# A change to a kernel

A Trainium2 kernel in raw Bass. Each change is traced through the code before it is run; then its result is given, and at the end why.

## The inputs

From the reference program:

~~~python
D_MODEL = 1024
BATCH = 1
SEQ = 256
DEPTH = 1
GRID_W = 64
CTX_LEN = 256
MLA_HEADS = 8
MLA_NOPE = 64
MLA_ROPE = 32
MLA_QK = MLA_NOPE + MLA_ROPE
MLA_V = 64
Q_LORA = 384
KV_LORA = 256
NA_HEADS = 8
NA_DIM = 64
NA_WIN_H = 8
NA_WIN_W = 16
MIX_WIDTH = MLA_HEADS * MLA_V + NA_HEADS * NA_DIM
Q_COLS = Q_LORA + NA_HEADS * NA_DIM
KV_COLS = KV_LORA + MLA_ROPE + 2 * NA_HEADS * NA_DIM
N_GROUPS = 4
EXPERTS_PER_GROUP = 4
N_EXPERTS = N_GROUPS * EXPERTS_PER_GROUP
TOP_K_IN_GROUP = 2
D_EXPERT = 512
Q_BLOCK = 128
ROPE_THETA = 10000.0
NORM_EPS = 1e-6
MASK_VALUE = -1e30
CHUNK = 64
D_MIX = D_MODEL
HEAD_DIM = 64
N_HEADS_A = 8
N_HEADS_B = 8
D_A = N_HEADS_A * HEAD_DIM
D_B = N_HEADS_B * HEAD_DIM
SG_BLOCK = 128
D_FF = 2816
CONV_W = 3
EPS = 1e-6
D_IN = 2 * D_A + 3 * D_B + N_HEADS_B
_drawn_inputs = setup_inputs
def setup_inputs(seed=0):
    out = dict(first_inputs(seed))
    for name, value in second_inputs(seed + 1).items():
        if name != "x":
            out[name + "_2"] = value
    return out
def setup_inputs(seed=0):
    import zlib
    import numpy as np
    out = dict(_drawn_inputs(seed))
    spreads = {}
    factors = {'b_mod': 2.728,
     'norm_attn_g': 8.0,
     'norm_ffn_g': 4.956,
     'q_a_norm_g': 8.0,
     'kv_a_norm_g': 8.0,
     'na_rel_bias': 4.467,
     'b_router_group': 8.0,
     'b_router_expert': 8.0,
     'norm_mix_g_2': 3.508,
     'sg_ln_g_2': 7.938,
     'norm_ffn_g_2': 11.191,
     'b_conv_2': 22.955,
     'norm_final_g_2': 21.554,
     'sg_b_2': 3.254}
    for name, (base, spread) in spreads.items():
        noise = np.random.default_rng([zlib.crc32(name.encode()), seed]).standard_normal(out[name].shape)
        drawn = base * np.exp(spread * noise) if base else spread * noise
        out[name] = __import__('jax').numpy.asarray(drawn.astype(out[name].dtype))
    for name, factor in factors.items():
        out[name] = (out[name] * factor).astype(out[name].dtype)
    return out
~~~

## The kernel

This version passes the check below. Parts that the changes do not touch are left out, as marked.

~~~python
from contextlib import ExitStack
import concourse.bass as bass
from concourse import mybir
P = 128
T = 256
D = 1024
KD = D // P
NT = T // P
H = 8
HD = 64
QK = 96
NOPE, ROPE = 64, 32
QL, KVL = 384, 256
# ... lines 14 to 18 left out
EPS = 1e-6
# ... lines 20 to 25 left out
SLOTS = 6
SLOT = 4096
# ... lines 28 to 34 stand in the diff
L_IN2 = L_MOE + 3 * NE
L_OUT2 = L_IN2 + 5
L_UP = L_OUT2 + 2
N_UP = NP // 2
L_DOWN = L_UP + N_UP
N_DOWN = (NP + 3) // 4
# ... lines 41 to 47 stand in the diff
        return (3, 4, 5, 2, 3,  4, 5)[n - L_IN2]
    if n < L_DOWN:
        return 2 + (n - L_UP) % 2
    return (4, 5, 3, 2, 4, 5)[n - L_DOWN]
def last_in_slot(n):
    before = [m for m in range(n) if slot_of(m) == slot_of(n)]
    return before[-1] if before else None
def landed_count(n):
    first = L_IN2 if n >= L_IN2 else 0
    return 16 * sum(1 for m in range(first, n + 1) if slot_of(m) == slot_of(n))
def columns(widths):
    at, out = 0, {}
    for name, w in widths:
        out[name] = at
        at += w
    return out, at
VEC, NVEC = columns([("c", 16), ("b_mod", 48), ("g_attn", 8), ("g_ffn", 8), ("g_qa", 3), ("g_kva", 2),
# ... lines 65 to 83 stand in the diff
BANK2 = [0, 1, 2, 3, 5, 4, 0, 1, 4, 5, 0, 6, 4, 5, 6, 7, 6, 7, 6, 7]
SG_BANK = (2, 3)
# ... lines 86 to 89 left out
def chunks(prod, loads, narrow):
    out = []
    for n, (kind, i, _e) in enumerate(prod):
        if kind in narrow:
            first, cols = narrow[kind]
            out.append((loads[kind], 0, KD, first + i * cols, cols, n))
        elif kind in loads and i == 0:
# ... lines 97 to 99 left out
CHUNK1 = chunks(PROD, {"ql": L_QL, "kvl": L_KVL, "naq": L_NAQ, "nak": L_NAK, "nav": L_NAV},
# ... lines 101 to 112 left out
def copied(prod, n):
    e = prod[n][2]
    return e, sum(1 for p in prod[:n + 1] if p[2] == e)
# ... lines 116 to 126 left out
def block_pair_kernel(nc, xT_d, ctxT_d, vec_d, row_d, con_d, w_mod, w_in, w_uq, w_ukv, bias_d, w_out,
                      wr_d, w_gate, w_up, w_down, w_in2, wf_d, sgw_d, w_out2, w_up2, w_down2, gfin_d, out_d):
    with ExitStack() as ctx:
        def sb(name, shape):
            return ctx.enter_context(nc.sbuf_tensor(name, shape, F32))
        def sem(name):
            return ctx.enter_context(nc.semaphore(name))
        banks = [ctx.enter_context(nc.psum_tensor(f"banks{i}", [P, 2, 512], F32)) for i in range(4)]
        bank = [banks[i // 2][:, i % 2, :] for i in range(8)]
        with ExitStack() as first:
            def sb_first(name, shape):
                return first.enter_context(nc.sbuf_tensor(name, shape, F32))
            ring = sb_first("ring", [P, SLOTS, SLOT])
# ... lines 140 to 142 left out
            arena = sb_first("arena", [P, 9216])
        with ExitStack() as early:
            def sb_early(name, shape):
                return early.enter_context(nc.sbuf_tensor(name, shape, F32R))
# ... lines 147 to 150 left out
        def sb_r(name, shape):
            return ctx.enter_context(nc.sbuf_tensor(name, shape, F32R))
# ... lines 153 to 160 left out
        xT = sb("xT", [P, KD, T])
        att = sb("att", [P, 4, 512])
        con = sb("con", [P, NCON])
# ... lines 164 to 166 left out
        rstd = sb("rstd", [P, 512])
# ... lines 168 to 172 left out
        mod = sb("mod", [P, 48, 2])
        A1 = sb("A1", [P, KD, 2])
# ... lines 175 to 183 left out
        ctxT = osb[:, :, :].rearrange("p a (b t) -> p (a b) t", t=T)
        hT = arena[:, 0:4096].rearrange("p (k t) -> p k t", t=2 * T)
# ... lines 186 to 193 left out
        modp = mixT[:, :, :].rearrange("p a t -> p (a t)")
# ... lines 195 to 205 left out
        naq = arena[:, 4096:5120].rearrange("p (i t) -> p i t", t=T)
        nak = arena[:, 5120:7168].rearrange("p (i t) -> p i t", t=2 * T)
        nav = arena[:, 7168:9216].rearrange("p (j n) -> p j n", n=512)
# ... lines 209 to 221 left out
        kr = mixT[:, 4:6, :].rearrange("p a t -> p (a t)")
# ... lines 223 to 227 left out
        ident = con[:, CON["ident"]:CON["ident"] + P]
        tri = con[:, CON["tri"]:CON["tri"] + P]
        upper = con[:, CON["upper"]:CON["upper"] + P]
        upper_ones = con[:, CON["upper"]:CON["upper"] + 2 * P]
        ones = con[:, CON["ones"]:CON["ones"] + P]
        namask = con[:, CON["namask"]:CON["namask"] + 64]
        same, turn, rot = (con[:, CON[name]:CON[name] + P] for name in ("same", "turn", "rot"))
        cos, sin = (con[:, CON[name]:CON[name] + T] for name in ("cos", "sin"))
# ... lines 236 to 242 stand in the diff
            return big[:, 3072 + 512 * (h % 2):3584 + 512 * (h % 2)].rearrange("p (j t) -> p j t", t=T)
        def chunk_src(chunk, c):
            load, k, nk, col, cols, _ = chunk[c]
# ... lines 246 to 248 left out
        def chunk_part(part, chunk, c):
            _, _, nk, _, cols, _ = chunk[c]
# ... lines 251 to 256 left out
        def down_half_of(d, half):
            at = (2 * (d % 2) + half) * D
# ... lines 259 to 262 left out
        def v_(name, i, n=1):
            return vec[:, VEC[name] + i:VEC[name] + i + n]
# ... lines 265 to 267 left out
        mod_streamed, mod_copied, mod_picked = sem("mod_streamed"), sem("mod_copied"), sem("mod_picked")
        mod_first = sem("mod_first")
        in_x, in_ctx, in_vec, in_con, in_row = sem("in_x"), sem("in_ctx"), sem("in_vec"), sem("in_con"), sem("in_row")
# ... lines 271 to 277 stand in the diff
        normed = sem("normed")
        in_rest, inv2 = sem("in_rest"), sem("inv2")
        in_wf, f_part, f_copied = sem("in_wf"), sem("f_part"), sem("f_copied")
        spread, y_made = sem("spread"), sem("y_made")
        shifted, shifted_lo = sem("shifted"), sem("shifted_lo")
        chunk_hi, chunk_lo = [sem(f"chunk_hi{i}") for i in range(2)], [sem(f"chunk_lo{i}") for i in range(2)]
        strip_read = sem("strip_read")
        prod_ready, prod_a, prod_d = sem("prod_ready"), sem("prod_a"), sem("prod_d")
        lat_sq, lat_ss, lat_var, lat_std, lat_done = (sem("lat_sq"), sem("lat_ss"), sem("lat_var"),
                                                      sem("lat_std"), sem("lat_done"))
# ... lines 288 to 318 left out
        out_done = sem("out_done")
# ... lines 320 to 327 stand in the diff
                return chunk_lo[0], max(c for c in range(len(CHUNK1)) if CHUNK1[c][0] == n) + 1
            if n < L_MOD2:
                return prod_ready, product(PROD, *{L_UQ: ("uq", 3), L_UKV: ("vm", 3)}[n])
# ... lines 331 to 335 left out
                return chunk_lo[1], max(c for c in range(len(CHUNK2)) if CHUNK2[c][0] == n) + 1
# ... lines 337 to 342 stand in the diff
        def yacc(m):
# ... lines 344 to 351 left out
        NORM_STEP, SUMMED, NORMED, SQUARED = [0, 2, 3, 4], [0, None, 2, 3], [0, None, 16, 24], [None, None, 0, 8]
        TAIL = 4
# ... lines 354 to 359 stand in the diff
            def issue(n, src, cols=SLOT):
# ... lines 361 to 379 stand in the diff
            issue(L_NAV, *w_in_part("nav"))
            issue(L_UQ, w_uq, 3 * 768)
            issue(L_UKV, w_ukv, 2 * 1024)
# ... lines 383 to 386 left out
            def expert_loads(i, before=None):
                for j in range(6):
                    n = L_MOE + j
                    if before is None:
                        sp.wait_ge(*((proj_out, KD) if slot_of(n) < 3 else through(last_in_slot(n))))
                    else:
                        sp.wait_ge(used, before + (j + 1))
                    src = (w_gate, w_up, w_down)[j // 2][i * 2 + j % 2]
                    sp.dma_start(ring[:, slot_of(n), :], src).then_inc(landed[slot_of(n)], 16)
# ... lines 396 to 398 left out
            sp.wait_ge(turns_ready, 1)
# ... lines 400 to 404 left out
            for n in range(5):
                if n < 4:
                    sp.wait_ge(used, more * 48 + (43, 44, 45, 48)[n])
# ... lines 408 to 412 left out
            with sp.Fori(0, (N_UP - 1) // 2 - 1) as i:
                for e in range(2):
                    sp.wait_ge(wide_lo, i * 8 + (4 * e + 4))
                    sp.dma_start(ring[:, slot_of(L_UP + e), :], w_up2[i * 2 + (2 + e)]
                                 ).then_inc(landed2[slot_of(L_UP + e)], 16)
# ... lines 418 to 421 left out
            for q in range(NT):
                for half in range(2):
                    cols = slice(half * 512, (half + 1) * 512)
                    sp.wait_ge(row_out, 2 * q + half + 1)
                    sp.dma_start(out_d[q * P:(q + 1) * P, cols], outtok[:, q, cols]).then_inc(out_done, 16)
# ... lines 427 to 432 stand in the diff
            pool.wait_ge(kr_done, 1)
# ... lines 434 to 459 left out
            pool.wait_ge(prod2_a, copied(PROD2, at2("nck", 3))[1])
# ... lines 461 to 466 left out
            pool.dma_start(g_row, gfin_d.broadcast_to([P, D])).then_inc(in_gfin, 16)
        @block.scalar
        def _(act):
            steps = [0]
            def link(ins):
                steps[0] += 1
                ins.then_inc(astep, 1)
                act.wait_ge(astep, steps[0])
            act.dma_start(vec[:, :], vec_d).then_inc(in_vec, 16)
            act.dma_start(con[:, 0:CON_FIRST], con_d[:, 0:CON_FIRST]).then_inc(in_con, 16)
            act.wait_ge(in_vec, 16)
            act.wait_ge(mod_first, 2)
# ... lines 479 to 508 stand in the diff
                act.wait_ge(prod_ready, n + 1)
                scale = 1.0
                if kind == "ql":
# ... lines 512 to 525 left out
                elif kind == "kn":
                    nc.scalar.activation(kT[nope_rows(0), 2 * i, :], src[nope_rows(0), :], ACT.Copy)
                    dst, src = kT[nope_rows(1), 2 * i + 1, :], src[nope_rows(1), :]
# ... lines 529 to 539 stand in the diff
                    nc.scalar.activation(rq, rq, ACT.Sqrt).then_inc(lat_std, 1)
                    nc.scalar.activation(rkv, rkv, ACT.Sqrt).then_inc(lat_std, 1)
                for c in chunks_after(CHUNK1, n):
# ... lines 543 to 557 left out
            def pair_copies(s):
                q = PAIRS[s][2]
                for e in range(2):
# ... lines 561 to 563 left out
                    nc.scalar.activation(ptT1[:, e, :, q * P:(q + 1) * P],
                                         bank[4 + e].rearrange("p (j t) -> p j t", t=P), ACT.Copy).then_inc(A["pt"], 1)
            for s in range(LAST + 2):
# ... lines 567 to 574 left out
                if s == 13:
                    act.wait_ge(mod_streamed, N_MOD)
                    nc.scalar.activation(modp2, bank[7], ACT.Copy).then_inc(mod_copied, 1)
# ... lines 578 to 752 left out
            for k in range(KD):
                act.wait_ge(normed, NORMED[3] + k + 1)
                nc.scalar.activation(h2_hi[:, k, :], h2[:, k, :], ACT.Copy).then_inc(h2_hi_done, 1)
            for half in range(2):
                up_hi(1, half)
            def pair(i, j, first=False, last=False):
# ... lines 759 to 771 left out
                for g in range(2):
                    at = i * 4 + (j + 22 * g)
                    nc.scalar.activation(yconv[:, b, g, :], bank[j % 4][:, g * T:(g + 1) * T], ACT.Identity,
                                         bias=vec[:, bass.ds(at + VEC["b_conv"], 1)],
                                         scale=vec[:, bass.ds(at + (VEC["w_conv"] + 88), 1)]).then_inc(conv0, 1)
# ... lines 777 to 791 left out
            for q in range(NT):
# ... lines 793 to 797 left out
                nc.scalar.activation(rs[:, 4 + q:5 + q], rs[:, 4 + q:5 + q], ACT.Sqrt).then_inc(row_std, 1)
# ... lines 799 to 805 stand in the diff
                arrive(n)
                w = slot(n, KD)
                for k in range(KD):
                    g = 32 * (k % 4)
                    last = nc.tensor.matmul(bank[b][g:g + 32, :], cs[:, k, C_AT - row:C_AT - row + 32], w[:, k, :],
                                            start=(first and k < 4), stop=(final and k >= 4), skip_group_check=True)
                last.then_inc(mod_streamed, 1)
# ... lines 813 to 838 stand in the diff
                    pe.wait_ge(sa if e == "A" else sd, count)
            def latent_sums():
                pe.wait_ge(lat_sq, 1)
                for k in range(3):
                    last = nc.tensor.matmul(bank[4][:, 0:T], ones, attf[:, k * T:(k + 1) * T],
                                            start=(k == 0), stop=(k == 2))
                last.then_inc(lat_ss, 1)
                for k in range(2):
                    last = nc.tensor.matmul(bank[5][:, :], ones, attf[:, 768 + 512 * k:1280 + 512 * k],
# ... lines 848 to 860 stand in the diff
                                                start=(part is w_hi and x is x_hi and k == 0),
                                                stop=(x is x_lo and k == KD - 1))
                return last
# ... lines 864 to 875 left out
            def strip_product(stage, chunk, cs_, dst, x_hi, x_lo, release=None, ks=range(KD)):
                for k in ks:
                    c = cs_[k // 2]
                    if k % 2 == 0:
                        pe.wait_ge(chunk_hi[stage], c + 1)
                        pe.wait_ge(chunk_lo[stage], c + 1)
# ... lines 882 to 885 left out
                    last = nc.tensor.matmul(dst, x_lo[:, k, :], chunk_part(w_hi, chunk, c)[:, k % 2, :],
                                            start=False, stop=(k == KD - 1))
# ... lines 888 to 894 stand in the diff
                bank_free(PROD, n, prod_a, prod_d)
                dst = bank[n % 4]
                if kind in loads and i == 0:
                    arrive(loads[kind])
# ... lines 899 to 911 stand in the diff
                elif kind in ("uq", "ur"):
# ... lines 913 to 916 left out
                    at = (i if kind == "uq" else 4 + i) * P
# ... lines 918 to 925 left out
                elif kind == "vm":
                    w = ring[:, slot_of(L_UKV), 0:2048].rearrange("p (k n) -> p k n", k=2)
                    for k in range(2):
# ... lines 929 to 935 stand in the diff
                elif kind == "rotq":
                    pe.wait_ge(prod_a, copied(PROD, UQ_FIRST)[1])
                    pe.wait_ge(prod_d, copied(PROD, UQ_FIRST + 1)[1])
# ... lines 939 to 979 left out
            pe.wait_ge(prod_a, total(PROD, "A"))
            pe.wait_ge(prod_d, total(PROD, "D"))
# ... lines 982 to 1004 left out
            def pair_values(i):
# ... lines 1006 to 1009 left out
                for j in range(4):
                    for e in range(2):
                        last = nc.tensor.matmul(bank[6][HD * e:HD * (e + 1), 0:T],
                                                v[:, j, (2 * hp + e) * HD:(2 * hp + e + 1) * HD], ptT1[:, e, j, :],
                                                start=(j == 0), stop=(j == 3))
                last.then_inc(A["pv"], 1)
            def picks():
                pe.wait_ge(mod_copied, 5)
                for t in range(4):
                    last = nc.tensor.matmul(bank[7][:, 8 * t:8 * t + 8], modp2[:, t * P:(t + 1) * P], pick8,
                                            start=True, stop=True)
                last.then_inc(mod_picked, 1)
            def out_part(stage, chunk, c, m, ks):
                high, low = chunk_part(w_hi, chunk, c + m), chunk_part(w_lo, chunk, c + m)
# ... lines 1024 to 1029 left out
            def out_split(stage, c, m):
                pe.wait_ge(chunk_hi[stage], c + m + 1)
                pe.wait_ge(chunk_lo[stage], c + m + 1)
# ... lines 1033 to 1036 left out
            def turn_x(k):
                pe.wait_ge(resid, k + 1)
                for q in range(NT):
                    last = nc.tensor.matmul(xtok(q, k // 4)[:, (k % 4) * P:(k % 4 + 1) * P], xT[:, k, q * P:(q + 1) * P],
                                            ident, is_transpose=True, start=(k % 4 == 0), stop=(k % 4 == 3),
# ... lines 1042 to 1433 left out
        def _(dve):
            steps = [0]
            def link(ins):
                steps[0] += 1
                ins.then_inc(vstep, 1)
                dve.wait_ge(vstep, steps[0])
            V = nc.vector
            def bc(ap, axis, shape):
                return ap.unsqueeze(axis).broadcast_to(shape)
            def low_part(dst, src, high):
                return V.tensor_tensor(dst, src, high.bitcast(F32), ALU.subtract)
            def chunk_to_lo(stage, chunk, c):
                dve.wait_ge(chunk_hi[stage], c + 1)
                low_part(chunk_part(w_lo, chunk, c), chunk_src(chunk, c), chunk_part(w_hi, chunk, c)
                         ).then_inc(chunk_lo[stage], 1)
# ... lines 1449 to 1451 left out
            dve.wait_ge(in_vec, 16)
            V.tensor_tensor(g_sq[:, :, 1], v_("g_final", 0, 8), v_("g_final", 0, 8), ALU.mult).then_inc(mod_first, 1)
            V.scalar_tensor_tensor(g_both[:, :], v_("g_final", 0, 8), D ** 0.5, v_("g_mix2", 0, 8), ALU.mult, ALU.mult
                                   ).then_inc(mod_first, 1)
            dve.wait_ge(sumsq, SUMMED[0] + 1)
# ... lines 1457 to 1491 stand in the diff
                dve.wait_ge(prod_ready, n + 1)
                if kind == "ql":
# ... lines 1494 to 1496 left out
                elif kind == "kr":
                    link(V.tensor_copy(tiny[:, 14:16], bank[4][:, T:T + 2]))
                    for half in range(2):
                        at = slice(half * T, (half + 1) * T)
# ... lines 1501 to 1515 left out
                        ins = V.tensor_copy(kT[nope_rows(e), 2 * i + e, :], src[nope_rows(e), :])
# ... lines 1517 to 1522 stand in the diff
                    ins = V.tensor_tensor(rtmp[:, 0, :], src[:, 0:T], sin, ALU.mult)
                elif kind == "rotq":
                    ins = V.tensor_tensor(rtmp, src[:, :].rearrange("p (r t) -> p r t", t=T), bc(sin, 1, [P, 2, T]), ALU.mult)
                ins.then_inc(prod_d, 1)
                if kind == "rotk":
                    dve.wait_ge(prod_d, copied(PROD, n)[1])
                    V.tensor_tensor(kr[:, 0:T], kr[:, 0:T], rtmp[:, 0, :], ALU.add).then_inc(kr_done, 1)
                if kind == "rotq":
                    link(V.tensor_tensor(qr, qr, bc(cos, 1, [P, 2, T]), ALU.mult))
                    dve.wait_ge(prod_d, copied(PROD, n)[1])
                    for h in range(4):
# ... lines 1534 to 1539 stand in the diff
                    V.tensor_scalar(rkv, bank[5][:, :], 1.0 / KVL, EPS, ALU.mult, ALU.add).then_inc(lat_var, 1)
# ... lines 1541 to 1547 stand in the diff
                    for k in range(2):
                        V.scalar_tensor_tensor(kvlat[:, k, :], kvlat[:, k, :], v_("g_kva", k), rkv, ALU.mult, ALU.mult
# ... lines 1550 to 1565 left out
            def pair_scale(s):
# ... lines 1567 to 1570 left out
                for e in range(2):
                    at = att[:, 2 * (s % 2) + e, :]
                    V.tensor_scalar(at, at, rinv[:, u + e:u + e + 1], None, ALU.mult).then_inc(A["scaled"], 1)
            def pair_outputs(i):
                dve.wait_ge(A["pv"], i + 1)
                high, src = mix_hi[0][:, i, :], bank[6][:, 0:T]
                link(V.tensor_copy(high, src))
                low_part(mix_lo[0][:, i, :], src, high).then_inc(A["out"], 1)
            def rest_of_mod():
                dve.wait_ge(mod_picked, 5)
                link(V.tensor_tensor(mod[:, 16:48, 0].rearrange("p (c t) -> p t c", t=4),
                                     bank[7][:, 0:32].rearrange("p (t c) -> p t c", t=4),
                                     v_("b_mod", 16, 32).rearrange("p (c t) -> p t c", t=4), ALU.add))
                link(V.scalar_tensor_tensor(A2[:, :], mod[:, 32:40, 0], 1.0, v_("g_ffn", 0, 8), ALU.add, ALU.mult))
# ... lines 1585 to 1630 left out
            V.tensor_tensor(wr_x, wr[:, :, :], bc(A2[:, :], 2, [P, KD, 32]), ALU.mult).then_inc(wr_scaled, 1)
# ... lines 1632 to 1906 left out
            for q in range(NT):
# ... lines 1908 to 1913 left out
                for half in range(2):
                    cols = slice(half * 512, (half + 1) * 512)
                    V.scalar_tensor_tensor(outtok[:, q, cols], ytok(q, half)[:, :], rs[:, 4 + q:5 + q], g_row[:, cols],
                                           ALU.mult, ALU.mult).then_inc(row_out, 1)
def kernel(**inputs):
# ... lines 1919 to 1937 left out
    con = _np.zeros((P, NCON), _np.float32)
# ... lines 1939 to 1949 left out
    half = ROPE // 2
    inv = (_np.float32(10000.0) ** (-_np.arange(0, half, 2, dtype=_np.float32) / _np.float32(half))).astype(_np.float32)
    pos = _np.arange(T)
    ang = _np.concatenate([(pos // GRID_W).astype(_np.float32)[:, None] * inv,
                           (pos % GRID_W).astype(_np.float32)[:, None] * inv], axis=1).T
    con[:, CON["cos"]:CON["cos"] + T] = _np.tile(_np.cos(ang), (8, 1))
# ... lines 1956 to 1963 stand in the diff
    dr = k[None] // GRID_W - q[:, None] // GRID_W + 7
    dc = _np.clip(k[None] % GRID_W - q[:, None] % GRID_W + 15, 0, 30)
# ... lines 1966 to 1969 left out
    def by_expert(w):
        return w.reshape(NE, -1, P, w.shape[2]).transpose(0, 2, 1, 3).reshape(NE, P, SLOT)
    def by_rows(w):
# ... lines 1973 to 1979 stand in the diff
    w_uq, w_ukv = a["w_uq"][0], a["w_ukv"][0]
# ... lines 1981 to 1983 left out
    feeds = {
# ... lines 1985 to 1988 left out
        "w_in2": by_columns(a["w_in_2"][0][:, 0:2560]), "wf": _np.concatenate([a["w_in_2"][0][:, 2560:], _np.zeros((D, 24), _np.float32)],
                                                           axis=1).reshape(KD, P, 32).transpose(1, 0, 2),
# ... lines 1991 to 2002 left out
~~~

## The check

Each version is built for the chip and then run in the instruction-level simulator with its race detector on. The run must end, and the outputs must be finite and agree with the reference within bounds. A version can fail by a data race, a semaphore race, a deadlock, NaN or inf, wrong values, a read of memory that it has not written, or a refusal by the build. The simulator fills memory that was never written with NaN and refuses most reads of bytes that still belong to an earlier tile.

## Change 1, to the kernel above

~~~diff
--- before.py
+++ after.py
@@ -28,7 +28,8 @@
 CAP = 64
 NPAIR = NE // 2
 N_MOD = 12
-L_QL, L_KVL, L_NAQ, L_NAK, L_NAV, L_UQ, L_UKV = range(4, 11)
+L_QL, L_MOD, L_NAQ, L_KVL, L_NAK, L_NAV, L_UQ, L_UKV = 0, 1, 5, 6, 7, 8, 9, 10
+MOD_ORDER = (0, 2, 1, 3)
 L_MOD2 = 11
 L_OUT = 19
 L_MOE = 21
@@ -41,7 +42,7 @@
 N_LOADS = L_DOWN + N_DOWN
 def slot_of(n):
     if n < L_MOE:
-        return (3, 4, 5, 2,  3, 4, 5, 3, 4, 5, 3,  4, 5, 3, 4, 5, 3, 4, 5,  3, 4)[n]
+        return (3,  4, 5, 2, 4,  5, 3, 4, 5, 3, 4,  5, 3, 4, 5, 3, 4, 5, 3,  4, 5)[n]
     if n < L_IN2:
         return (3, 4, 5, 0, 1, 2)[(n - L_MOE) % 6]
     if n < L_UP:
@@ -65,19 +66,19 @@
                      ("g_final", 8), ("g_mix2", 8), ("g_ffn2", 8), ("b_conv", 44), ("w_conv", 132),
                      ("sg_b", 8)])
 ROW, NROW = columns([("b_router", 20), ("f_bias", 8), ("sg_ln", 512)])
-CON, NCON = columns([("upper", 128), ("ones", 128), ("pick", 2), ("pick8", 8), ("pick20", 20), ("ident", 128), ("tri", 128),
+CON, NCON = columns([("upper", 128), ("ones", 128), ("pick4", 4), ("pick8", 8), ("pick20", 20), ("ident", 128), ("tri", 128),
                      ("namask", 64), ("same", 128), ("turn", 128), ("rot", 128), ("cos", T), ("sin", T), ("desc", 4),
                      ("iota", 64)])
 CON_FIRST = CON["ident"]
-PROD = ([("ql", i, "AD"[i % 2]) for i in range(3)] + [("kvl", 0, "D"), ("kvl", 1, "A"), ("kr", 0, "D")]
-        + [("naq", i, "AD"[i % 2]) for i in range(4)]
+PROD = ([("ql", i, "AD"[i % 2]) for i in range(3)] + [("naq", i, "AD"[i % 2]) for i in range(4)]
+        + [("kvl", 0, "D"), ("kvl", 1, "A"), ("kr", 0, "D")]
         + [("nak", i, "AD"[i % 2]) for i in range(4)] + [("krs", 0, "D"), ("rotk", 0, "D")]
         + [("nav", i, "AD"[i % 2]) for i in range(4)]
         + [("ur", 0, "A"), ("ur", 1, "D"), ("uq", 0, "A"), ("uq", 1, "D"), ("rotq", 0, "D"), ("uq", 2, "A"),
            ("uq", 3, "A"), ("kn", 0, "A"), ("kn", 1, "D"), ("kn", 2, "A"), ("kn", 3, "D")]
         + [("vm", i, "AD"[i % 2]) for i in range(4)])
-N_BEFORE_LAT = 10
-W_IN = {"ql": (0, QL), "kvl": (QL, 288), "naq": (QL + 288, 512), "nak": (QL + 800, 512), "nav": (QL + 1312, 512)}
+N_BEFORE_LAT = 12
+W_IN = {"ql": (0, QL), "naq": (QL, 512), "kvl": (QL + 512, 288), "nak": (QL + 800, 512), "nav": (QL + 1312, 512)}
 PROD2 = ([("va", i, "A") for i in range(2)] + [("u", i, "A") for i in range(2)] + [("q", 0, "A"), ("f", 0, "D"),
          ("k", 0, "A"), ("cq", 0, "D")] + [("nck", i, "A") for i in range(4)] + [("q", 1, "A"), ("k", 1, "A")]
          + [("v", i, "A") for i in range(2)] + [(kind, i, "A") for i in range(2, 4) for kind in ("q", "k")])
@@ -236,7 +237,7 @@
         iota = con[:, CON["iota"]:CON["iota"] + CAP]
         pick20 = con[:, CON["pick20"]:CON["pick20"] + 20]
         pick8 = con[:, CON["pick8"]:CON["pick8"] + 8]
-        pick = con[:, CON["pick"]:CON["pick"] + 2]
+        pick4 = con[:, CON["pick4"]:CON["pick4"] + 4]
         desc = con[:, CON["desc"]:CON["desc"] + 4]
         ptT1 = osb[:, :, :].rearrange("p e (j t) -> p e j t", t=T)
         def ptT(h):
@@ -271,7 +272,7 @@
         in_sg, in_bias = sem("in_sg"), sem("in_bias")
         silu_c = sem("silu_c")
         vstep, astep = sem("vstep"), sem("astep")
-        squares, squared = [sem("squares0")], sem("squared")
+        x_sq, ctx_sq, squared = sem("x_sq"), sem("ctx_sq"), sem("squared")
         sumsq = sem("sumsq")
         var = sem("var")
         std = sem("std")
@@ -320,8 +321,8 @@
         def through(n):
             def product(prod, kind, i):
                 return [p[:2] for p in prod].index((kind, i)) + 1
-            if n < 4:
-                return mod_streamed, n + 1
+            if L_MOD <= n < L_MOD + 4:
+                return mod_streamed, n - L_MOD + 1
             if n == L_KVL:
                 return prod_ready, product(PROD, "kr", 0)
             if n < L_UQ:
@@ -337,6 +338,8 @@
             if n < L_UP:
                 return chunk_lo[1], OUT2 + 4 * (n - L_OUT2 + 1)
             return wide_lo, 4 * (n - L_UP + 1)
+        def home(n):
+            return arena[:, 4096:8192] if n == L_MOD + 2 else ring[:, slot_of(n), :]
         block = ctx.enter_context(nc.Block())
         def xtok(q, half):
             return bank[4 + 2 * q + half]
@@ -354,6 +357,7 @@
         def ytok(q, half):
             return bank[4 + 2 * q + half]
         NAV_DONE = [p[:2] for p in PROD].index(("nav", 3)) + 1
+        KVL_FIRST = [p[:2] for p in PROD].index(("kvl", 0))
         UQ_FIRST = [p[:2] for p in PROD].index(("ur", 0))
         @block.sync
         def _(sp):
@@ -361,19 +365,19 @@
                 prev = last_in_slot(n)
                 if prev is not None and not L_MOE <= prev < L_IN2:
                     sp.wait_ge(*through(prev))
-                sp.dma_start(ring[:, slot_of(n), 0:cols], src).then_inc(
+                sp.dma_start(home(n)[:, 0:cols], src).then_inc(
                     (landed2 if n >= L_IN2 else landed)[slot_of(n)], 16)
             def w_in_part(name):
                 first, width = W_IN[name]
                 return w_in[:, KD * first:KD * (first + width)], KD * width
             sp.dma_start(xT[:, :, :], xT_d).then_inc(in_x, 16)
+            issue(L_QL, *w_in_part("ql"))
             for n in range(4):
-                issue(n, w_mod[n])
+                issue(L_MOD + n, w_mod[MOD_ORDER[n]])
             sp.dma_start(ctxT, ctxT_d).then_inc(in_ctx, 16)
-            issue(L_QL, *w_in_part("ql"))
+            issue(L_NAQ, *w_in_part("naq"))
             issue(L_KVL, *w_in_part("kvl"))
             sp.dma_start(con[:, CON_FIRST:NCON], con_d[:, CON_FIRST:NCON]).then_inc(in_rest, 16)
-            issue(L_NAQ, *w_in_part("naq"))
             sp.dma_start(row[:, :], row_d.broadcast_to([P, NROW])).then_inc(in_row, 16)
             sp.dma_start(wr[:, :, :], wr_d).then_inc(in_row, 16)
             issue(L_NAK, *w_in_part("nak"))
@@ -427,6 +431,10 @@
             sp.wait_ge(out_done, 16 * 2 * NT)
         @block.gpsimd
         def _(pool):
+            for n in (4, 2, 1):
+                pool.wait_ge(ctx_sq, {4: 1, 2: 2, 1: 3}[n])
+                nc.gpsimd.tensor_tensor(hT[:, 0:n, T:2 * T], hT[:, 0:n, T:2 * T], hT[:, n:2 * n, T:2 * T], ALU.add
+                                        ).then_inc(ctx_sq, 1)
             def rope_rows(h):
                 return slice(32 * rope_group(h), 32 * rope_group(h) + 32)
             pool.wait_ge(shifted_lo, 2 * KD)
@@ -479,30 +487,32 @@
             nc.scalar.activation(cs[:, :, C_AT:C_AT + 2], vec[:, 0:16].rearrange("p (k c) -> p k c", c=2), ACT.Silu
                                  ).then_inc(silu_c, 1)
             act.wait_ge(in_x, 16)
-            nc.scalar.activation(hT[:, :, 0:T], xT[:, :, :], ACT.Square).then_inc(squares[0], 1)
+            nc.scalar.activation(hT[:, :, 0:T], xT[:, :, :], ACT.Square).then_inc(x_sq, 1)
             act.wait_ge(var, NORM_STEP[0] + 1)
             nc.scalar.activation(rstd[:, 0:T], rstd[:, 0:T], ACT.Sqrt).then_inc(std, 1)
-            for half in range(4):
-                act.wait_ge(mod_streamed, half + 1)
-                nc.scalar.activation(modp[:, half * 512:(half + 1) * 512], bank[half][:, :], ACT.Copy
-                                     ).then_inc(mod_copied, 1)
             def chunk_to_hi(stage, chunk, c):
                 load = chunk[c][0]
                 if c == 0 or chunk[c - 1][0] != load:
                     act.wait_ge((landed2 if load >= L_IN2 else landed)[slot_of(load)], landed_count(load))
                 nc.scalar.activation(chunk_part(w_hi, chunk, c), chunk_src(chunk, c), ACT.Copy
                                      ).then_inc(chunk_hi[stage], 1)
-            for c in range(3):
-                chunk_to_hi(0, CHUNK1, c)
-            for s in range(2):
-                if s == 1:
-                    chunk_to_hi(0, CHUNK1, 3)
-                    act.wait_ge(var, NORM_STEP[0] + 2)
-                    nc.scalar.activation(rstd[:, T:2 * T], rstd[:, T:2 * T], ACT.Sqrt).then_inc(std, 1)
-                for k in range(KD):
+            def mod_copy(half):
+                act.wait_ge(mod_streamed, 2 * half + 2)
+                nc.scalar.activation(modp[:, half * 512:(half + 1) * 512], bank[4 + half], ACT.Copy).then_inc(mod_copied, 1)
+            def shift(s, ks):
+                for k in ks:
                     act.wait_ge(normed, NORMED[0] + KD * s + k + 1)
                     nc.scalar.activation(hT_hi[:, k, s * T:(s + 1) * T], hT[:, k, s * T:(s + 1) * T], ACT.Identity,
                                          bias=mod[:, k, s:s + 1]).then_inc(shifted, 1)
+            for c in range(3):
+                chunk_to_hi(0, CHUNK1, c)
+            mod_copy(0)
+            shift(0, range(4))
+            mod_copy(1)
+            act.wait_ge(in_ctx, 16)
+            nc.scalar.activation(hT[:, :, T:2 * T], ctxT, ACT.Square).then_inc(ctx_sq, 1)
+            shift(0, range(4, KD))
+            chunk_to_hi(0, CHUNK1, 3)
             def out_of_psum(n):
                 kind, i, e = PROD[n]
                 src = bank[n % 4]
@@ -529,11 +539,15 @@
                 elif kind == "vm":
                     dst, src = vm[:, i, :], src[:, :]
                 nc.scalar.activation(dst, src, ACT.Copy, scale=scale).then_inc(prod_a, 1)
-            done = 0
             for n, (kind, i, e) in enumerate(PROD):
-                if n == 5:
-                    act.wait_ge(prod_d, copied(PROD, 3)[1])
-                    act.wait_ge(prod_a, copied(PROD, 4)[1])
+                if n == 2:
+                    act.wait_ge(var, NORM_STEP[0] + 2)
+                    nc.scalar.activation(rstd[:, T:2 * T], rstd[:, T:2 * T], ACT.Sqrt).then_inc(std, 1)
+                if n == 3:
+                    shift(1, range(KD))
+                if n == KVL_FIRST + 2:
+                    act.wait_ge(prod_d, copied(PROD, KVL_FIRST)[1])
+                    act.wait_ge(prod_a, copied(PROD, KVL_FIRST + 1)[1])
                     nc.scalar.activation(attf[:, 0:1792], lat[:, :], ACT.Square).then_inc(lat_sq, 1)
                 if n == N_BEFORE_LAT:
                     act.wait_ge(lat_var, 2)
@@ -799,7 +813,7 @@
         @block.tensor
         def _(pe):
             def slot(n, k):
-                return ring[:, slot_of(n), 0:SLOT // k * k].rearrange("p (k n) -> p k n", k=k)
+                return home(n)[:, 0:SLOT // k * k].rearrange("p (k n) -> p k n", k=k)
             def arrive(n):
                 pe.wait_ge((landed2 if n >= L_IN2 else landed)[slot_of(n)], landed_count(n))
             def mod_stream(n, b, row=0, first=True, final=True):
@@ -813,26 +827,10 @@
             def mod_pick(half):
                 pe.wait_ge(mod_copied, half + 1)
                 for t in range(4):
-                    c = 8 * half + 2 * t
-                    last = nc.tensor.matmul(bank[6][:, c:c + 2], modp[:, (4 * half + t) * P:(4 * half + t + 1) * P], pick,
+                    at = 16 * half + 4 * t
+                    last = nc.tensor.matmul(bank[6][:, at:at + 4], modp[:, (4 * half + t) * P:(4 * half + t + 1) * P], pick4,
                                             start=True, stop=True)
                 last.then_inc(mod_picked, 1)
-            pe.wait_ge(silu_c, 1)
-            def square_sum(part):
-                pe.wait_ge(squares[0], part + 1)
-                at = slice(part * T, (part + 1) * T)
-                for k in range(KD):
-                    last = nc.tensor.matmul(bank[7][:, at], ones, hT[:, k, at], start=(k == 0), stop=(k == KD - 1))
-                last.then_inc(sumsq, 1)
-            for half in range(4):
-                mod_stream(half, half)
-                if half == 0:
-                    pe.wait_ge(in_con, 16)
-                    square_sum(0)
-                else:
-                    mod_pick(half - 1)
-            mod_pick(3)
-            square_sum(1)
             def bank_free(prod, n, sa, sd):
                 if n >= 4:
                     e, count = copied(prod, n - 4)
@@ -848,13 +846,14 @@
                                             start=(k == 0), stop=(k == 1))
                 last.then_inc(lat_ss, 1)
             loads = {"ur": L_UQ, "kn": L_UKV, "vm": L_UKV}
-            def tile_product(stage, chunk, c, dst, x_hi, x_lo, hi_done, lo_done, passes=range(3)):
+            def tile_product(stage, chunk, c, dst, x_hi, x_lo, hi_done, lo_done, passes=range(3),
+                             ks=range(KD)):
                 pe.wait_ge(chunk_hi[stage], c + 1)
                 for n in passes:
                     part, x, done = ((w_hi, x_hi, hi_done), (w_lo, x_hi, None), (w_hi, x_lo, lo_done))[n]
                     if part is w_lo:
                         pe.wait_ge(chunk_lo[stage], c + 1)
-                    for k in range(KD):
+                    for k in ks:
                         if done is not None:
                             pe.wait_ge(done[0], done[1] + k + 1)
                         last = nc.tensor.matmul(dst, chunk_part(part, chunk, c)[:, k, :], x[:, k, :],
@@ -888,7 +887,28 @@
                     if release is not None and k % 2 == 1 and k < KD - 1:
                         last.then_inc(release, 1)
                 return last
+            def latent_q(n, ks):
+                return tile_product(0, CHUNK1, n, bank[n][:, 0:T], hT_hi[:, :, 0:T], hT_lo[:, :, 0:T],
+                                    (shifted, 0) if n == 0 else None, (shifted_lo, 0) if n == 0 else None, ks=ks)
+            pe.wait_ge(silu_c, 1)
+            pe.wait_ge(in_con, 16)
+            pe.wait_ge(x_sq, 1)
+            for k in range(KD):
+                last = nc.tensor.matmul(bank[7][:, 0:T], ones, hT[:, k, 0:T], start=(k == 0), stop=(k == KD - 1))
+            last.then_inc(sumsq, 1)
+            mod_stream(L_MOD, 4, 0, True, False)
+            mod_stream(L_MOD + 1, 4, 2, False, True)
+            mod_pick(0)
+            latent_q(0, range(4))
+            mod_stream(L_MOD + 2, 5, 0, True, False)
+            latent_q(1, range(4))
+            latent_q(2, range(4))
+            mod_stream(L_MOD + 3, 5, 2, False, True)
+            mod_pick(1)
             for n, (kind, i, _e) in enumerate(PROD):
+                if n == 3:
+                    pe.wait_ge(ctx_sq, 4)
+                    nc.tensor.matmul(bank[7][:, T:2 * T], ones, hT[:, 0, T:2 * T], start=True, stop=True).then_inc(sumsq, 1)
                 if n == N_BEFORE_LAT:
                     pe.wait_ge(in_rest, 16)
                     latent_sums()
@@ -899,13 +919,14 @@
                 if kind == "kr":
                     arrive(L_KVL)
                     last = rope_keys(dst, bank[4][:, T:T + 2])
-                elif kind in ("ql", "kvl", "naq", "nak"):
+                elif kind == "ql":
+                    last = latent_q(n, range(4, KD))
+                elif kind in ("kvl", "naq", "nak"):
                     c = chunks_of(CHUNK1, n)[0]
-                    cols = T if kind in ("ql", "naq") else 2 * T
-                    first = {0: 0, 3: KD}.get(n)
+                    cols = T if kind == "naq" else 2 * T
+                    first = n == KVL_FIRST
                     last = tile_product(0, CHUNK1, c, dst[:, 0:cols], hT_hi[:, :, 0:cols], hT_lo[:, :, 0:cols],
-                                        None if first is None else (shifted, first),
-                                        None if first is None else (shifted_lo, first))
+                                        (shifted, KD) if first else None, (shifted_lo, KD) if first else None)
                 elif kind == "nav":
                     last = strip_product(0, CHUNK1, chunks_of(CHUNK1, NAV_DONE - 1), dst[:, :],
                                          hT_hi[:, :, i * P:(i + 1) * P], hT_lo[:, :, i * P:(i + 1) * P])
@@ -929,7 +950,7 @@
                         last = nc.tensor.matmul(dst[:, :], kvlat[:, k, i * P:(i + 1) * P], w[:, k, 512:1024],
                                                 start=(k == 0), stop=(k == 1))
                 elif kind == "krs":
-                    pe.wait_ge(prod_d, copied(PROD, 5)[1])
+                    pe.wait_ge(prod_d, copied(PROD, KVL_FIRST + 2)[1])
                     last = nc.tensor.matmul(dst[:, :], same, kr_parts, start=True, stop=True)
                 elif kind == "rotk":
                     last = nc.tensor.matmul(dst[:, 0:T], turn, kr_parts[:, 0:T], start=True, stop=True)
@@ -1457,35 +1478,33 @@
             V.tensor_scalar(rstd[:, 0:T], bank[7][:, 0:T], 1.0 / D, EPS, ALU.mult, ALU.add).then_inc(var, 1)
             dve.wait_ge(std, NORM_STEP[0] + 1)
             link(V.reciprocal(rstd[:, 0:T], rstd[:, 0:T]))
-            dve.wait_ge(in_ctx, 16)
-            V.tensor_tensor(hT[:, :, T:2 * T], ctxT, ctxT, ALU.mult).then_inc(squares[0], 1)
-            dve.wait_ge(mod_picked, 4)
-            dve.wait_ge(in_vec, 16)
-            link(V.tensor_tensor(mod[:, 0:16, :], bank[6][:, 0:32].rearrange("p (n c) -> p n c", c=2),
-                                 bc(v_("b_mod", 0, 16), 2, [P, 16, 2]), ALU.add))
-            link(V.scalar_tensor_tensor(A1[:, :, :], mod[:, 8:16, :], 1.0, bc(v_("g_attn", 0, 8), 2, [P, 8, 2]),
-                                        ALU.add, ALU.mult))
-            for s in range(2):
-                if s == 1:
-                    dve.wait_ge(sumsq, SUMMED[0] + 2)
-                    V.tensor_scalar(rstd[:, T:2 * T], bank[7][:, T:2 * T], 1.0 / D, EPS, ALU.mult, ALU.add
-                                    ).then_inc(var, 1)
-                    chunk_to_lo(0, CHUNK1, 3)
-                    dve.wait_ge(std, NORM_STEP[0] + 2)
-                    link(V.reciprocal(rstd[:, T:2 * T], rstd[:, T:2 * T]))
-                for k in range(KD):
-                    src = (xT, ctxT)[s][:, k, :]
-                    V.scalar_tensor_tensor(hT[:, k, s * T:(s + 1) * T], src, A1[:, k, s:s + 1],
+            for c in range(3):
+                chunk_to_lo(0, CHUNK1, c)
+            def modulation(half):
+                def block(t):
+                    return t.rearrange("p (i u) c -> p i u c", i=2)[:, :, 4 * half:4 * half + 4, :]
+                dve.wait_ge(mod_picked, half + 1)
+                link(V.tensor_tensor(block(mod[:, 0:16, :]),
+                                     bank[6][:, 16 * half:16 * half + 16].rearrange("p (t i c) -> p i t c", t=4, i=2),
+                                     block(bc(v_("b_mod", 0, 16), 2, [P, 16, 2])), ALU.add))
+                ks = slice(4 * half, 4 * half + 4)
+                link(V.scalar_tensor_tensor(A1[:, ks, :], mod[:, 8 + 4 * half:12 + 4 * half, :], 1.0,
+                                            bc(v_("g_attn", 4 * half, 4), 2, [P, 4, 2]), ALU.add, ALU.mult))
+            def scaled_by_norm(s, ks):
+                for k in ks:
+                    V.scalar_tensor_tensor(hT[:, k, s * T:(s + 1) * T], (xT, ctxT)[s][:, k, :], A1[:, k, s:s + 1],
                                            rstd[:, s * T:(s + 1) * T], ALU.mult, ALU.mult).then_inc(normed, 1)
-                if s == 0:
-                    for c in range(3):
-                        chunk_to_lo(0, CHUNK1, c)
-                for k in range(KD):
+            def shifted_low(s, ks):
+                for k in ks:
                     dve.wait_ge(shifted, KD * s + k + 1)
                     V.scalar_tensor_tensor(hT_lo[:, k, s * T:(s + 1) * T], hT[:, k, s * T:(s + 1) * T],
                                            mod[:, k, s:s + 1], hT_hi[:, k, s * T:(s + 1) * T].bitcast(F32),
                                            ALU.add, ALU.subtract).then_inc(shifted_lo, 1)
-            dve.wait_ge(in_rest, 16)
+            for half in range(2):
+                modulation(half)
+                scaled_by_norm(0, range(4 * half, 4 * half + 4))
+                shifted_low(0, range(4 * half, 4 * half + 4))
+            chunk_to_lo(0, CHUNK1, 3)
             def out_of_psum(n):
                 kind, i, e = PROD[n]
                 src = bank[n % 4]
@@ -1517,6 +1536,7 @@
                 elif kind == "vm":
                     ins = V.tensor_copy(vm[:, i, :], src[:, :])
                 elif kind == "krs":
+                    dve.wait_ge(in_rest, 16)
                     V.tensor_tensor(kr[:, 0:T], src[:, 0:T], cos, ALU.mult)
                     ins = V.tensor_copy(kr[:, T:2 * T], src[:, T:2 * T])
                 elif kind == "rotk":
@@ -1534,6 +1554,16 @@
                         rows = slice(32 * rope_group(h), 32 * rope_group(h) + 32)
                         V.tensor_tensor(qT[rows, h:H:4, :], qr[rows], rtmp[rows], ALU.add)
             for n, (kind, i, e) in enumerate(PROD):
+                if n == 2:
+                    dve.wait_ge(sumsq, SUMMED[0] + 2)
+                    V.tensor_scalar(rstd[:, T:2 * T], bank[7][:, T:2 * T], 1.0 / D, EPS, ALU.mult, ALU.add
+                                    ).then_inc(var, 1)
+                if n == 3:
+                    dve.wait_ge(std, NORM_STEP[0] + 2)
+                    link(V.reciprocal(rstd[:, T:2 * T], rstd[:, T:2 * T]))
+                    scaled_by_norm(1, range(KD))
+                if n == 4:
+                    shifted_low(1, range(KD))
                 if n == N_BEFORE_LAT:
                     dve.wait_ge(lat_ss, 2)
                     V.tensor_scalar(rq, bank[4][:, 0:T], 1.0 / QL, EPS, ALU.mult, ALU.add).then_inc(lat_var, 1)
@@ -1541,7 +1571,7 @@
                     dve.wait_ge(lat_std, 2)
                     link(V.reciprocal(rq, rq))
                     link(V.reciprocal(rkv, rkv))
-                    dve.wait_ge(prod_a, copied(PROD, 4)[1])
+                    dve.wait_ge(prod_a, copied(PROD, KVL_FIRST + 1)[1])
                     for k in range(3):
                         V.scalar_tensor_tensor(qlat[:, k, :], qlat[:, k, :], v_("g_qa", k), rq, ALU.mult, ALU.mult
                                                ).then_inc(lat_done, 1)
@@ -1956,8 +1986,7 @@
     con[:, CON["sin"]:CON["sin"] + T] = _np.tile(_np.sin(ang), (8, 1))
     con[:, CON["desc"]:CON["desc"] + 4] = [4.0, 3.0, 2.0, 1.0]
     con[:, CON["iota"]:CON["iota"] + CAP] = 1 + _np.arange(CAP)
-    con[:, CON["pick"]] = i[:, 0] % 32 == 0
-    con[:, CON["pick"] + 1] = i[:, 0] % 32 == 1
+    con[:, CON["pick4"]:CON["pick4"] + 4] = i % 32 == _np.arange(4)
     con[:, CON["pick8"]:CON["pick8"] + 8] = i % 32 == 2 * _np.arange(8)
     con[:, CON["pick20"]:CON["pick20"] + 20] = i % 32 == _np.arange(20)
     q, k = _np.arange(T), _np.arange(T)
@@ -1973,7 +2002,7 @@
         return w.reshape(-1, P, w.shape[1]).transpose(1, 0, 2).reshape(P, -1)
     w_in = a["w_in"][0]
     w_in = _np.concatenate([by_rows(w_in[:, at:at + width]) for at, width in
-                            ((0, QL), (896, 288), (384, 512), (1184, 512), (1696, 512))], axis=1)
+                            ((0, QL), (384, 512), (896, 288), (1184, 512), (1696, 512))], axis=1)
     w_up2 = a["w_up_2"][0].reshape(KD, P, 2, N_UP, 2 * P).transpose(3, 1, 0, 2, 4).reshape(N_UP, P, SLOT)
     def columns_of(w, heads, first, n):
         return [w[:, h * (w.shape[1] // H) + first:h * (w.shape[1] // H) + first + n] for h in heads]
~~~

### Trace

1. Hunks in order.
- Load numbers: L_QL=0, L_MOD=1..4, NAQ=5, KVL=6, NAK=7, NAV=8; MOD_ORDER; `slot_of` table.
- `pick` becomes `pick4` (4 columns of `con`); PROD puts naq before kvl; N_BEFORE_LAT is 12; W_IN reordered.
- `squares` is replaced by `x_sq` and `ctx_sq`; `through` is reindexed; `home(n)` sends L_MOD+2 to `arena[:, 4096:8192]`.
- SP issue order changes; gpsimd gains three adds on `hT`.
- Scalar: `mod_copy(half)` on banks 4 and 5, `shift`, the ctx square, and hooks at n==2, 3 and KVL_FIRST+2.
- Tensor: `mod_pick` with 4 columns, `latent_q` in two halves of k, the ctx sum at n==3.
- Vector: `modulation`, `scaled_by_norm`, `shifted_low`, a moved `in_rest` wait.
- Host: `pick4` values and the `w_in` order.

2. Slots. The table holds 1+4+6+8+2 = 21 entries, matching L_MOE=21. QL is slot 3, MOD 4,5,2,4, NAQ 5, KVL 3, NAK 4, NAV 5, UQ 3, UKV 4. The MOD load n=4 waits for `through(1)` = mod_streamed 1; NAQ waits for `through(2)` = mod_streamed 2; NAK waits for mod_streamed 4. PE reaches the first stream without needing ctx or NAQ, so no cycle arises at the loads. NAQ's `landed_count(5)` is 32 on slot 5 (n=2 and n=5), as issued.

3. `home(3)` is arena 4096:8192, the bytes of naq, nak and part of nav. Could a PSUM copy overwrite it before PE reads it? The first naq copy waits for `prod_ready` 4, set by a matmul issued after `mod_stream(L_MOD + 2, ...)`. The Trainium skill's TensorE page says MATMULs start and complete in program order, so that read is finished. Landing is counted on `landed[2]`, 16.

4. Modulation values. Bank 4 takes parts 0 (rows 0,1) and 2 (rows 2,3) of each 32-row group; `first=True, final=False` and then `False, True` keep one accumulation. `pick4` sums the four groups, giving columns (part0 c0,c1, part2 c0,c1). With `"p (t i c) -> p i t c"`, i=0 lands at n=0..3 and i=1 at n=8..11 for half 0; half 1 gives 4..7 and 12..15. The values agree with A1's indices 8+4*half.

5. Bank 6: does `mod_pick(1)` write while DVE reads columns 0:16? PE passes `latent_q(0, range(4))` first, which waits for `shifted` 1..4, which follow `normed`, which follow the linked read in `modulation(0)`. Closed by `(shifted, 0)`.

6. Context squares. ACT writes `hT[:, :, T:2*T]` and sets ctx_sq=1; Pool adds 4, 2 and 1 blocks, each waiting for 1, 2, 3 and incrementing, so the count ends at 4. Each Pool step waits on its predecessor, and all operands are SBUF. PE waits for 4, then sums `hT[:, 0, T:2T]` into bank 7. DVE's earlier read of bank 7 columns 0:T precedes `normed`, hence precedes the ACT square.

7. n==2 and n==3 hooks. DVE at n==2 waits for sumsq 2, which PE sets before product 3 and after products 0..2; those need no bank release. ACT's n==2 waits for var 2; DVE's n==3 waits for std 2; ACT's n==3 waits for normed 9..16. No circle appears. KVL_FIRST=7 waits for shifted 9..16 through `(shifted, KD)`.

8. `latent_q` halves. Start is only at w_hi, x_hi, k==0 and stop at x_lo, k==7; banks 0, 1 and 2 each hold one group while the mod streams go to bank 5. PE's `latent_q(0, range(4))` needs chunk_hi and chunk_lo 1, which ACT and DVE issue before `mod_copy(0)` and `modulation(0)`. No hang here.

9. Bank 4 near n==12. kr (n=9) writes `bank[4][:, T:T + 2]` and DVE reads it. `latent_sums` now runs before product 12, after `bank_free` for n=11, which waits only for product 7; lat_sq waits for products 7 and 8. Formerly kr was n=5 and `bank_free` at n=9 covered it. So nothing printed orders DVE's two-column read against the write of columns 0:T in the same bank; the chunk refills after each product are in left-out lines. The bytes are disjoint, and two full products of PE work lie between, so an actual overlap is unlikely. It stays a possible bank conflict, not a certain one.

10. Removed increments. The old ACT loop `for half in range(4)` incremented `mod_copied` four times, and old PE called `mod_pick` for halves 0..3, making `mod_picked` 4. The new code calls `mod_copy(0)` and `mod_copy(1)`: mod_copied = 2. It calls `mod_pick(0)` and `mod_pick(1)`: mod_picked = 2. Do the later users of these semaphores move with them?

11. At s==13 ACT waits for `mod_streamed, N_MOD`; that still counts 4+8 = 12, so it can pass, and the copy of bank 7 adds one: mod_copied = 3. `picks()` is unchanged and holds `pe.wait_ge(mod_copied, 5)`. Before, 4+1 = 5; now the printed increments end at 3. `rest_of_mod()` likewise holds `dve.wait_ge(mod_picked, 5)`, where the total would be 2+1 = 3. The old totals met 5 exactly, so the printed increments accounted for the thresholds. PE blocks in `picks`, on every schedule, and DVE's threshold in `rest_of_mod` cannot be met either.

12. Remaining: `pick4` widens `con` by two columns; `modp` uses columns 0:1024 of mixT, clear of kr. `in_rest` is waited for before `cos` is read in krs (n=14). The host order (0,QL), (384,512), (896,288) matches W_IN. `copied(PROD, KVL_FIRST + 2)` names kr correctly.

13. Weighing: the stale thresholds of 5 against totals of 3 stop PE, and DVE behind it, on every schedule. The bank 4 order of step 9 is only possible and touches disjoint columns. The forecast is a hang, in the attention phase where `picks` is reached.

Verdict before the run: it deadlocks (chance of passing: 3 in 100).

### Result

The version failed with a data race.

~~~text
PsumBankConflict: PSUM bank conflict (core 0): PE WRITE(banks2) and the earlier DVE READ(banks2) both use PSUM bank 4, partitions 0-31, and nothing orders them: the earlier instruction is DVE instruction #63 and engine PE is only synchronized with DVE instructions through #61.
Prior Instruction I-5006 : DVE TensorCopy wait:S[prod_ready]>=10 out=[dt.float32@tiny_set+14:[[16, 128], [1, 2]]] in=[dt.float32@banks2_set+256:[[1024, 128], [1, 2]]]  update:S[vstep]++1
Current Instruction I-1787 :  PE Matmult wait:S[lat_sq]>=1 out=[dt.float32@banks2_set:[[1024, 128], [1, 256]]] in=[dt.float32@att_set:[[2048, 128], [1, 256]], dt.float32@con_set+128:[[1572, 128], [1, 128]]] start_tensor_calc=True stop_tensor_calc=False tile_size=(128, 128) tile_position=(0, 0) 
~~~

## Trying a fix

Step 9 found it: I-5006, DVE #63, is kr's read of bank 4; I-1787 is the first matmul of `latent_sums`; PE knows DVE only through #61. PE needs `prod_d` 5, which kr's copy sets. Step 11's thresholds of 5, against totals of 3, need mending too.

~~~diff
--- before.py
+++ after.py
@@ -838,4 +838,5 @@
             def latent_sums():
                 pe.wait_ge(lat_sq, 1)
+                pe.wait_ge(prod_d, copied(PROD, KVL_FIRST + 2)[1])
                 for k in range(3):
                     last = nc.tensor.matmul(bank[4][:, 0:T], ones, attf[:, k * T:(k + 1) * T],
@@ -1036,5 +1037,5 @@
                 last.then_inc(A["pv"], 1)
             def picks():
-                pe.wait_ge(mod_copied, 5)
+                pe.wait_ge(mod_copied, 3)
                 for t in range(4):
                     last = nc.tensor.matmul(bank[7][:, 8 * t:8 * t + 8], modp2[:, t * P:(t + 1) * P], pick8,
@@ -1608,5 +1609,5 @@
                 low_part(mix_lo[0][:, i, :], src, high).then_inc(A["out"], 1)
             def rest_of_mod():
-                dve.wait_ge(mod_picked, 5)
+                dve.wait_ge(mod_picked, 3)
                 link(V.tensor_tensor(mod[:, 16:48, 0].rearrange("p (c t) -> p t c", t=4),
                                      bank[7][:, 0:32].rearrange("p (t c) -> p t c", t=4),
~~~

DVE links the bank 4 read before kr's `prod_d` increment, so the new wait orders it before both latent sums. DVE reaches that increment at n==9, before it waits for `lat_ss` at n==12, so no circle arises. Thresholds of 3 equal the two early copies and picks plus the later one. The risk left is a left-out line that relies on the old counts or order; a pass is likely. Chance of passing: 84 in 100.

The patched version passed the check.

The run confirms that the three edits together pass; it was not run on a chip. The wait cures the missing order and gives up only PE's freedom to start the latent sums before kr's copies end. The thresholds were not tested alone. One phrase is imprecise: "`prod_d` 5, which kr's copy sets". The reported copy raises `vstep`; the line `ins.then_inc(prod_d, 1)` after the branches sets 5.

## Why change 1 failed

The deciding rule is per bank and quadrant, not per byte, in the check's message and in the Trainium skill's PSUM page. By that page, two engines in one bank and quadrant collide if they coincide, even at disjoint columns. On a chip the two could therefore collide; that was not run.

Before the change kr was n=5 and `N_BEFORE_LAT` was 10, so `bank_free` for n=9 awaited kr (`prod_d` 3).

The trace in hindsight. Step 13 went wrong. It put the `mod_copied` and `mod_picked` thresholds first and called the bank 4 order "only possible and touches disjoint columns". Step 9 had already found the pair, then weakened it with "an actual overlap is unlikely". The check has a race detector, and an absent order is enough for it; the accesses need not coincide.

The order of events was printed: `latent_sums()` runs inside the PROD loop, while `picks()` is defined only after that loop and so can only be called later. The race is met first.

The hang of steps 10 and 11 follows from the printed counts. The race stopped the run earlier, so no run showed the hang. In the patched version both waits read 3, which the printed increments reach.

To carry over. When a product list is reordered, recount which product the last bank-release wait before each extra PSUM write covers, and treat unordered accesses of two engines to one bank and quadrant as a fault even at disjoint columns. When two faults are found, forecast the one that the run reaches first.
